# A change to a kernel

A Trainium2 kernel in Tile. Each change is traced through the code before it is run; then its result is given, and at the end why.

## The inputs

From the reference program:

~~~python
D_MODEL = 1024
BATCH = 1
SEQ = 512
DEPTH = 2
DEC_BATCH = 8
DEC_SEQ = 4
PAST_LEN = 2048
PAGE_SIZE = 128
HEAD_DIM = 64
SWA_Q_HEADS = 8
SWA_KV_HEADS = 2
SWA_GROUP = SWA_Q_HEADS // SWA_KV_HEADS
WINDOW = 128
ROPE_THETA = 10000.0
GLA_HEADS = 4
GLA_DK = 64
GLA_DV = 128
GLA_LOWRANK = 16
GLA_GATE_TEMP = 16.0
GLA_CHUNK = 64
MEM_LEN = 256
XA_HEADS = 4
XA_HEAD_DIM = 128
XA_W = XA_HEADS * XA_HEAD_DIM
D_FF = 2816
EPS = 1e-6
SWA_Q_W = SWA_Q_HEADS * HEAD_DIM
SWA_KV_W = SWA_KV_HEADS * HEAD_DIM
GLA_K_W = GLA_HEADS * GLA_DK
GLA_V_W = GLA_HEADS * GLA_DV
MIX_W = SWA_Q_W + GLA_V_W
_IN_WIDTHS = (SWA_Q_W, SWA_KV_W, SWA_KV_W, GLA_K_W, GLA_K_W, GLA_V_W, GLA_V_W, GLA_LOWRANK)
IN_W = sum(_IN_WIDTHS)
IN_SPLITS = tuple(int(s) for s in np.cumsum(_IN_WIDTHS)[:-1])
kernel_name = "hymba_swa_gla_macaron_memxattn_step"
~~~

The reference program's inputs, by name, type and shape:

~~~text
x_prompt: float32 [1, 512, 1024]
x_sample: float32 [8, 4, 1024]
cache_swa_k: float32 [2, 8, 128, 2, 64]
cache_swa_v: float32 [2, 8, 128, 2, 64]
state_gla: float32 [2, 8, 4, 64, 128]
cache_mem_k: float32 [2, 8, 256, 4, 128]
cache_mem_v: float32 [2, 8, 256, 4, 128]
mem_prompt: float32 [1, 256, 1024]
ffn1_norm: float32 [2, 1024]
ffn1_wg: float32 [2, 1024, 2816]
ffn1_wu: float32 [2, 1024, 2816]
ffn1_wd: float32 [2, 2816, 1024]
mix_norm: float32 [2, 1024]
w_in: float32 [2, 1024, 2320]
swa_q_norm: float32 [2, 64]
swa_k_norm: float32 [2, 64]
swa_sinks: float32 [2, 8]
gla_w_gate: float32 [2, 16, 256]
gla_b_gate: float32 [2, 256]
gla_out_norm: float32 [2, 128]
w_out: float32 [2, 1024, 1024]
xa_norm: float32 [2, 1024]
mem_norm: float32 [2, 1024]
xa_wq: float32 [2, 1024, 512]
xa_wk: float32 [2, 1024, 512]
xa_wv: float32 [2, 1024, 512]
xa_q_norm: float32 [2, 128]
xa_k_norm: float32 [2, 128]
xa_wo: float32 [2, 512, 1024]
ffn2_norm: float32 [2, 1024]
ffn2_wg: float32 [2, 1024, 2816]
ffn2_wu: float32 [2, 1024, 2816]
ffn2_wd: float32 [2, 2816, 1024]
~~~

## The kernel

This version passes the check below. Parts that the changes do not touch are left out, as marked.

~~~python
from contextlib import ExitStack
import concourse.bass as bass
import concourse.tile as tile
from concourse import mybir
from concourse._compat import with_exitstack
F32 = mybir.dt.float32
F32R = mybir.dt.float32r
U32 = mybir.dt.uint32
AF = mybir.ActivationFunctionType
ALU = mybir.AluOpType
AX = mybir.AxisListType
PSUM = bass.MemoryType.PSUM
L = 2
D = 1024
KB = 8
T = 512
NB = 8
NT = 4
S = NB * NT
N = T + S
HN = N // 2
FF = 22
CHUNKS = [2, 4, 4, 4, 4, 4]
MEM = 256
SL_GU1, SL_DN1, SL_IN, SL_OUT = 0, 44, 66, 84
SL_XK, SL_XV, SL_XQ, SL_XO = 92, 96, 100, 104
SL_GU2, SL_DN2, NSL = 108, 152, 174
C_G1, C_GM, C_GX, C_G2, C_GMEM = 0, 8, 16, 24, 32
C_QN, C_KN, C_ON, C_XQN, C_XKN, C_BG, C_SK, C_SKS, NC = 40, 41, 42, 43, 44, 45, 47, 55, 56
K_COS, K_SIN, K_RST, K_ID = 0, 544, 1088, 1632
K_MC, K_MP, K_NEG, K_SMP, K_BAT = 1760, 1888, 2016, 2144, 2464
K_SUM, K_ROW, K_HQ, K_HX, M_PRV, M_GLA, M_GLS, K_END = 2472, 2536, 2792, 2800, 2804, 2932, 3060, 3092
TOK = (0, 128, 256, 384, N - 128)
# ... lines 34 to 59 left out
):
    nc = tc.nc
    act, dve, pe, pool = nc.scalar, nc.vector, nc.tensor, nc.gpsimd
    cst = ctx.enter_context(tc.tile_pool(name="cst", bufs=1))
    bigp = ctx.enter_context(tc.tile_pool(name="big", bufs=9))
    wp = ctx.enter_context(tc.tile_pool(name="w", bufs=1))
    tp = ctx.enter_context(tc.tile_pool(name="tmp", bufs=1))
    chp = ctx.enter_context(tc.tile_pool(name="cache", bufs=3))
    lay = ctx.enter_context(tc.tile_pool(name="lay", bufs=1))
    smp = ctx.enter_context(tc.tile_pool(name="sm", bufs=4))
    pm = ctx.enter_context(tc.tile_pool(name="pm", bufs=2, space=PSUM))
    pa = ctx.enter_context(tc.tile_pool(name="pa", bufs=4, space=PSUM))
    def big(dt=F32):
        return bigp.tile([128, 4, N], dt, tag="big", name="big")
    BUFS = {"z": 3, "u": 6, "s": 4, "pt": 4, "r": 2}
    def tmp(tag, dt=F32):
        return tp.tile([128, N], dt, tag=tag, bufs=BUFS[tag], name=tag)
    def cache():
        return chp.tile([128, 1024], F32, tag="cache", name="cache")
    def psm():
        return pm.tile([128, 2, 512], F32, tag="pm", name="pm")
    def psa():
        return pa.tile([128, 512], F32, tag="pa", name="pa")
    def hv(t):
        return t.rearrange("p (a n) -> p a n", a=2)
    def load(l, i):
        raw = wp.tile([128, 1024], F32, tag="raw", bufs=3, name="raw")
        nc.sync.dma_start(out=raw, in_=wts[l, i])
        return raw
    xt = [cst.tile([128, N], F32, name=f"x{m}") for m in range(KB)]
    col = cst.tile([128, L, NC], F32, name="col")
    nc.sync.dma_start(out=col, in_=cols)
    for m in range(2):
        nc.sync.dma_start(out=xt[m], in_=x0[:, m, :])
    ready = load(0, SL_GU1)
    for m in range(2, KB):
        nc.sync.dma_start(out=xt[m], in_=x0[:, m, :])
    ready = [ready, load(0, SL_GU1 + 1)]
    kc = cst.tile([128, K_END], F32, name="kc")
    nc.sync.dma_start(out=kc, in_=consts)
    km = kc.bitcast(U32)
    eps = cst.tile([128, 1], F32, name="eps")
    dve.memset(eps, 1e-6)
    nsink = cst.tile([128, L, 9], F32, name="nsink")
    dve.tensor_scalar(out=nsink, in0=col[:, :, C_SK:C_SK + 9], scalar1=-1.0, scalar2=None, op0=ALU.mult)
    cos, sin, rst = kc[:, K_COS:K_COS + N], kc[:, K_SIN:K_SIN + N], kc[:, K_RST:K_RST + N]
    ident = kc[:, K_ID:K_ID + 128]
    ones = cst.tile([128, 128], F32, name="ones")
    pool.memset(ones, 1.0)
    sum_q, sum_x = (kc[:, K_SUM + 32 * i:K_SUM + 32 * i + 32] for i in range(2))
    sum_k, one = sum_q[:, 0:2], ones[:, 0:1]
    neg = kc[:, K_NEG:K_NEG + 128]
    qbd = cst.tile([128, NB, 32], F32, name="qbd")
    pool.memset(qbd, 0.0)
    gbd = cst.tile([128, 2, N], F32, name="gbd")
    pool.memset(gbd, 0.0)
    am = [cst.tile([128, 4, 128], F32, name=f"am{i}") for i in range(2)]
    for a in am:
        pool.memset(a, 0.0)
    ams = cst.tile([32, 4, 32], F32, name="ams")
    pool.memset(ams, 0.0)
    AHEAD = 1
    made, order = [], []
    for l in range(L):
        def ffn_order(gu, dn):
            f, d = 0, dn
            for c, n in enumerate(CHUNKS):
                order.extend((l, gu + 2 * f + i) for i in range(2 * n))
                f += n
                if c:
                    order.extend((l, d + i) for i in range(CHUNKS[c - 1]))
                    d += CHUNKS[c - 1]
            order.extend((l, d + i) for i in range(CHUNKS[-1]))
        ffn_order(SL_GU1, SL_DN1)
        order.extend((l, SL_IN + i) for i in (2, 3, 0, 1, *range(4, 18)))
        order.extend((l, SL_OUT + i) for i in (4, 5, 6, 7, 0, 1, 2, 3))
        for s in (SL_XK, SL_XQ, SL_XV, SL_XO):
            order.extend((l, s + i) for i in range(4))
        ffn_order(SL_GU2, SL_DN2)
    def weights(l, i):
        while order and len(made) <= AHEAD:
            made.append((order[0], *parts(*order.pop(0))))
        slab, hi, lo = made.pop(0)
        assert slab == (l, i)
        return hi, lo
    def parts(l, i):
        raw = ready.pop(0) if ready else load(l, i)
        hi = wp.tile([128, 1024], F32R, tag="hi", bufs=2, name="hi")
        lo = wp.tile([128, 1024], F32R, tag="lo", bufs=2, name="lo")
        act.copy(out=hi, in_=raw)
        dve.tensor_tensor(out=lo, in0=raw, in1=hi.bitcast(F32), op=ALU.subtract)
        return hi, lo
    def split(src, hi, lo):
        act.copy(out=hi, in_=src)
        dve.tensor_tensor(out=lo, in0=src, in1=hi.bitcast(F32), op=ALU.subtract)
    def product(ps, terms, first=False):
        if first:
            steps = [q for wh, wl, xh, xl in terms for q in ((wh, xh), (wh, xl), (wl, xh))]
        else:
            steps = [q for wh, _, xh, xl in terms for q in ((wh, xh), (wh, xl))]
            steps += [(wl, xh) for _, wl, xh, _ in terms]
        for i, (w, x) in enumerate(steps):
            for h in range(2):
                pe.matmul(
                    ps[:, h, :HN], w, x[:, h * HN:(h + 1) * HN], start=i == 0, stop=i == len(steps) - 1
                )
    def rows(n=5):
        return smp.tile([128, 2, n, 1], F32, tag="rows", bufs=3, name="rows")
    def by_token(ps, c, sq, cols):
        for b, t in enumerate(TOK):
            pe.matmul(ps[:, b, c:c + cols.shape[1]], sq[:, t:t + 128], cols, start=True, stop=True)
    def roots(rt, ps, inv):
        act.activation(out=rt[:, 0], in_=ps, func=AF.Sqrt, scale=inv, bias=eps)
        dve.reciprocal(out=rt[:, 0], in_=rt[:, 0])
        dve.tensor_tensor(out=rt[:, 1], in0=rt[:, 0], in1=rt[:, 0], op=ALU.mult)
    def inverse(parts, rt, inv, w, scale):
        n = rt.shape[2]
        v = smp.tile([128, 5, 8], F32, tag="inv", bufs=4, name="inv")[:, 0:n, 0:w]
        for b, ps in parts:
            e = b + ps.shape[1]
            vb = v[:, b:e]
            if len(ps.shape) == 4:
                vb = vb.rearrange("p b (j e) -> p b j e", e=ps.shape[3])
            r2 = rt[:, 1, b:e]
            if len(ps.shape) == 4:
                r2 = r2.unsqueeze(3)
            dve.tensor_tensor(out=vb, in0=ps, in1=r2.to_broadcast(list(ps.shape)), op=ALU.mult)
        act.activation(out=v, in_=v, func=AF.Sqrt, scale=inv, bias=eps)
        dve.reciprocal(out=v, in_=v)
        dve.scalar_tensor_tensor(
            out=v, in0=v, scalar=scale, in1=rt[:, 0].to_broadcast([128, n, w]), op0=ALU.mult, op1=ALU.mult
        )
        return v
    def row_sums(sqs, sel):
        comp = tmp("z")
        for s in halves():
            ps = psa()
            for j, sq in enumerate(sqs):
                pe.matmul(
                    ps[32 * j:32 * j + 32, :HN], sel, sq[:, s], start=True, stop=True, tile_position=(0, 32 * j)
                )
            act.copy(out=comp[:, s], in_=ps[:, :HN])
        out = [(0, psa().rearrange("p (b j c) -> p b j c", b=4, j=4)), (4, psa()[:, 0:128].rearrange("p (b j c) -> p b j c", b=1, j=4))]
        for b, t in enumerate(TOK):
            pe.transpose(out[b // 4][1][:, b % 4].rearrange("p j c -> p (j c)"), comp[:, t:t + 128], ident)
        return out
    def by_row(v, w, mask):
        ps = psa()[:, 0:2 * w].rearrange("p (g h) -> p g h", g=2)
        for g in range(2):
            pe.matmul(
                ps[:, g, :], kc[:, K_ROW + 128 * g:K_ROW + 128 * g + 128], v[:, 4, 0:w], start=True, stop=True
            )
        f = smp.tile([128, 2, 9], F32, tag="byrow", bufs=2, name="byrow")
        dve.tensor_tensor(
            out=f[:, :, 0:w], in0=ps, in1=kc[:, mask:mask + w].unsqueeze(1).to_broadcast([128, 2, w]), op=ALU.mult
        )
        dve.tensor_reduce(out=f[:, :, 8:9], in_=f[:, :, 0:w], axis=AX.X, op=ALU.add)
        return f[:, :, 8]
    def spread_tokens(ps, tail, v):
        for b in range(4):
            pe.transpose(ps[:, b * 128:b * 128 + 128], v[:, b].to_broadcast([128, 128]), ident)
        pe.matmul(tail, v[:, 4].to_broadcast([128, 128]), ident[:, 96:128], start=True, stop=True)
    class Normed:
        def __init__(self, g):
            self.g = g
            self.hi, self.lo = [big(F32R), big(F32R)], [big(F32R), big(F32R)]
            self.acc = tmp("u")
            self.r = tmp("r")
            self.rt = rows()
        def operands(self, m):
            g = self.g[:, m:m + 1]
            hi, lo = self.hi[m // 4][:, m % 4, :], self.lo[m // 4][:, m % 4, :]
            act.activation(out=hi, in_=xt[m], func=AF.Copy, scale=g)
            dve.scalar_tensor_tensor(
                out=lo, in0=xt[m], scalar=g, in1=hi.bitcast(F32), op0=ALU.mult, op1=ALU.subtract
            )
        def squares(self, m):
            if m == 0:
                act.activation(out=self.acc, in_=xt[m], func=AF.Square)
            else:
                sq = tmp("u")
                act.activation(out=sq, in_=xt[m], func=AF.Square)
                dve.tensor_tensor(out=self.acc, in0=self.acc, in1=sq, op=ALU.add)
            if m == KB - 1:
                ps = psa()[:, 0:5].rearrange("p (b h) -> p b h", b=5)
                by_token(ps, 0, self.acc, one)
                roots(self.rt, ps, 1.0 / D)
                r = self.rt[:, 0, :, 0:1]
                ps, tail = psa(), psa()
                spread_tokens(ps, tail[:, 0:S], r)
                act.copy(out=self.r[:, 0:T], in_=ps)
                act.copy(out=self.r[:, T:N], in_=tail[:, 0:S])
        def block(self, m):
            if m < KB - 2:
                self.operands(m)
                self.squares(m)
            else:
                self.squares(m)
                self.operands(m)
        def terms(self, hi, lo):
            out = []
            for k in range(KB):
                c = slice(k * 128, k * 128 + 128)
                out.append((hi[:, c], lo[:, c], self.hi[k // 4][:, k % 4, :], self.lo[k // 4][:, k % 4, :]))
            return out
        def scaled(self, ps, dst):
            dve.tensor_tensor(out=hv(dst), in0=ps[:, :, :HN], in1=hv(self.r), op=ALU.mult)
    def residual(ps, m, scale, nxt):
        x = xt[m]
        if scale == 1.0:
            dve.tensor_tensor(out=hv(x), in0=ps[:, :, :HN], in1=hv(x), op=ALU.add)
        else:
            dve.scalar_tensor_tensor(
                out=hv(x), in0=ps[:, :, :HN], scalar=scale, in1=hv(x), op0=ALU.mult, op1=ALU.add
            )
        if nxt is not None:
            nxt.block(m)
    def halves():
        return [slice(0, HN), slice(HN, N)]
    def taken(ps, g, dst):
        sq = tmp("u")
        act.activation(out=hv(dst), in_=ps[:, :, :HN], func=AF.Copy, scale=g)
        act.activation(out=hv(sq), in_=ps[:, :, :HN], func=AF.Square)
        return sq
    def ffn(l, nx, gu, dn, nxt, late=False, aside=None):
        def up(f, hh, hl):
            g, u = psm(), psm()
            hi, lo = weights(l, gu + 2 * f)
            if late and f == 0:
                for m in range(KB):
                    nx.squares(m)
            product(g, nx.terms(hi, lo))
            hi, lo = weights(l, gu + 2 * f + 1)
            product(u, nx.terms(hi, lo))
            t = tmp("z")
            nx.scaled(g, t)
            act.activation(out=t, in_=t, func=AF.Silu)
            v = tmp("u")
            dve.tensor_tensor(out=hv(v), in0=u[:, :, :HN], in1=hv(t), op=ALU.mult)
            dve.tensor_tensor(out=v, in0=v, in1=nx.r, op=ALU.mult)
            split(v, hh, hl)
        sl = [0]
        def down(n, hh, hl, last):
            per = 8 // n
            for q in range(KB // per):
                hi, lo = weights(l, dn + sl[0])
                sl[0] += 1
                for i in range(per):
                    ps = psm()
                    product(ps, [
                        (hi[:, (f * per + i) * 128:(f * per + i + 1) * 128],
                         lo[:, (f * per + i) * 128:(f * per + i + 1) * 128], hh[:, f, :], hl[:, f, :])
                        for f in range(n)
                    ])
                    residual(ps, q * per + i, 0.5, last)
        prev, f0 = None, 0
        for n in CHUNKS:
            hh, hl = big(F32R), big(F32R)
            for i in range(n):
                up(f0 + i, hh[:, i, :], hl[:, i, :])
            f0 += n
            if prev is not None:
                down(*prev, None)
            prev = (n, hh, hl)
            if aside is not None and f0 == 10:
                aside()
        down(*prev, nxt)
    def swa_scores(l, n, kv, qt, kt, fq):
        sink, ns = col[:, l, C_SK + 4 * kv:C_SK + 4 * kv + 4], nsink[:, l, 4 * kv:4 * kv + 4]
        q0 = n * 128
        rows = slice(64 * kv, 64 * kv + 64)
        s = tmp("s")[:, :512].rearrange("p (j k) -> p j k", j=4)
        prev = km[:, M_PRV:M_PRV + 128].unsqueeze(1).to_broadcast([128, 4, 128])
        if n == 0:
            ps = psm()[:, 0].rearrange("p (j k) -> p j k", j=4)
            for j in range(4):
                pe.matmul(ps[:, j, :], qt[rows, j, 0:128], kt[rows, 0:128], start=True, stop=True)
            act.copy(out=s, in_=ps)
            dve.copy_predicated(out=s, mask=prev, data=neg.unsqueeze(1).to_broadcast([128, 4, 128]))
        else:
            ps = psm().rearrange("p a (j k) -> p (a j) k", j=2)
            for j in range(4):
                pe.matmul(ps[:, j, :], qt[rows, j, q0:q0 + 128], kt[rows, q0 - 128:q0 + 128], start=True, stop=True)
            act.copy(out=s, in_=ps[:, :, 128:256])
            dve.copy_predicated(out=s, mask=prev, data=ps[:, :, 0:128])
        sm = smp.tile([128, 4, 4], F32, tag="sm", name="sm")
# ... lines 346 to 350 left out
        for j in range(4):
            act.activation(
                out=s[:, j, :], in_=s[:, j, :], func=AF.Exp, scale=f[:, j:j + 1], bias=nm[:, j:j + 1],
                accum_out=su[:, j:j + 1],
            )
        dve.tensor_tensor(out=es, in0=nm, in1=sink, op=ALU.add)
        act.activation(out=es, in_=es, func=AF.Exp)
        dve.tensor_tensor(out=su, in0=su, in1=es, op=ALU.add)
        dve.reciprocal(out=su, in_=su)
        dve.tensor_tensor(out=s, in0=s, in1=su.unsqueeze(2).to_broadcast([128, 4, 128]), op=ALU.mult)
# ... lines 361 to 363 left out
        out = []
        for m in (K_MC, K_MP)[:1 if n == 0 else 2]:
            out.append(tmp("pt")[:, :512])
            dve.tensor_tensor(
                out=out[-1].rearrange("p (j k) -> p j k", j=4), in0=pt,
# ... lines 369 to 371 left out
    def swa_values(n, pts, vtok, ah, al):
        o = psa()
        for kv in range(2):
            rows = slice(64 * kv, 64 * kv + 64)
            for i, p in enumerate(pts[kv]):
                pe.matmul(o[rows, :], vtok[:, n - i, rows], p, start=i == 0, stop=i == len(pts[kv]) - 1)
        q = slice(n * 128, n * 128 + 128)
        split(o.rearrange("p (j k) -> p j k", j=4), ah[:, :, q], al[:, :, q])
    def swa_sample(l, qt, kt, fq, vs, ah, al):
# ... lines 381 to 385 left out
        for kv in range(2):
            rows = slice(64 * kv, 64 * kv + 64)
            act.copy(
                out=qbd[rows, :, 16 * kv:16 * kv + 16].rearrange("p b (j t) -> p j b t", j=4),
                in_=qt[rows, :, T:N].rearrange("p j (b t) -> p j b t", t=NT),
            )
        ps = psa()[:, :320].rearrange("p (g k) -> p g k", g=2)
        for b in range(NB):
            r = slice(32 * (b % 4), 32 * (b % 4) + 32)
            pe.matmul(
                ps[r, b // 4, 0:128], qbd[:, b, :], kch[:, b * 128:b * 128 + 128], start=True, stop=True,
                tile_position=(0, 32 * (b % 4)),
            )
        for g in range(2):
# ... lines 400 to 402 left out
            )
        s = tmp("s")[:, :320].rearrange("p (g k) -> p g k", g=2)
        dve.tensor_tensor(
            out=s, in0=ps, in1=kc[:, K_SMP:K_SMP + 320].rearrange("p (g k) -> p g k", g=2), op=ALU.add
        )
        sm = smp.tile([128, 4, 4], F32, tag="sm", name="sm")
        nm, es, su = sm[:, 0, 0:2], sm[:, 1, 0:2], sm[:, 2, 0:2]
        dve.tensor_reduce(out=es, in_=s, axis=AX.X, op=ALU.max)
        dve.scalar_tensor_tensor(out=nm, in0=es, scalar=-1.0, in1=f, op0=ALU.mult, op1=ALU.mult)
        dve.tensor_scalar(out=nm, in0=nm, scalar1=nsink[:, l, 8:9], scalar2=None, op0=ALU.min)
        for g in range(2):
            act.activation(
                out=s[:, g, :], in_=s[:, g, :], func=AF.Exp, scale=f[:, g:g + 1], bias=nm[:, g:g + 1],
                accum_out=su[:, g:g + 1],
            )
        act.activation(out=es, in_=nm, func=AF.Exp, bias=col[:, l, C_SKS:C_SKS + 1])
        dve.tensor_tensor(out=su, in0=su, in1=es, op=ALU.add)
        dve.reciprocal(out=su, in_=su)
        dve.tensor_tensor(out=s, in0=s, in1=su.unsqueeze(2).to_broadcast([128, 2, 160]), op=ALU.mult)
        pt = psa()
        for g in range(2):
            pe.transpose(pt[:, g * 128:g * 128 + 128], s[:, g, 0:128], ident)
            pe.transpose(pt[0:32, 256 + g * 128:256 + g * 128 + 128], s[:, g, 128:160], ident)
        pts = tmp("pt")
        act.copy(out=pts[:, 0:256], in_=pt[:, 0:256])
        act.copy(out=pts[0:32, 256:512], in_=pt[0:32, 256:512])
        o = psa()
        pe.matmul(o[:, 0:256], vs, pts[0:32, 256:512], start=True, stop=False)
        for b in range(NB):
            pe.matmul(
                o[:, 32 * b:32 * b + 32], vch[:, b * 128:b * 128 + 128], pts[:, 32 * b:32 * b + 32],
                start=False, stop=b == NB - 1,
            )
        ov = o[:, 0:256].rearrange("p (b v j t) -> p v j b t", b=NB, v=2, j=4)
        for kv in range(2):
            rows = slice(64 * kv, 64 * kv + 64)
            split(
                ov[rows, kv],
# ... lines 441 to 443 left out
    def mixer(l, nx, nxt):
        nc.sync.dma_start(out=o_ks[l, :, 0:124, :], in_=ck[l, :, 4:128, :])
        nc.sync.dma_start(out=o_vs[l, :, 0:124, :], in_=cv[l, :, 4:128, :])
        wl = lay.tile([128, KB, 32], F32, tag="wlr", name="wlr")
        nc.sync.dma_start(out=wl, in_=wlr[l])
        wg = lay.tile([128, 256], F32, tag="w1", name="wgate")
# ... lines 450 to 453 left out
        def raw_block(i):
            hi, lo = weights(l, SL_IN + i)
            ps = psm()
            product(ps, nx.terms(hi, lo))
            return ps
        def block(i, dst):
            nx.scaled(raw_block(i), dst)
        qk = big()
        q_t, k_t = [qk[:, 0, :], qk[:, 1, :]], [qk[:, 2, :], qk[:, 3, :]]
        ktok = lay.tile([128, 4, 256], F32, tag="ktok", name="ktok")
        kst = lay.tile([32, 256], F32, tag="w1", name="kst")
        ends = lay.tile([128, 2, 16], F32, tag="ends", name="ends")
        for i in range(2):
            block(2 + i, k_t[i])
        zl = tmp("z")
        for h in range(2):
            ps = psa()
            for i in range(2):
                for g in range(4):
                    pe.matmul(
                        ps[32 * g:32 * g + 32, :HN], wl[:, 2 * g + i, :], xt[2 * g + i][:, h * HN:(h + 1) * HN],
                        start=(i == 0), stop=(i == 1), tile_position=(0, 32 * g),
                    )
            s = slice(h * HN, (h + 1) * HN)
            dve.tensor_tensor(out=zl[:, s], in0=ps[:, :HN], in1=nx.r[:, s], op=ALU.mult)
        cum = []
        for i in range(2):
            bg = col[:, l, C_BG + i:C_BG + i + 1]
            e, la = tmp("u"), tmp("z")
            for s in halves():
                ps = psa()[:, :HN]
                pe.matmul(ps, wg[:, i * 128:i * 128 + 128], zl[:, s], start=True, stop=True)
                act.activation(out=e[:, s], in_=ps, func=AF.Abs, bias=bg)
                dve.tensor_scalar(out=la[:, s], in0=ps, scalar1=bg, scalar2=0.0, op0=ALU.add, op1=ALU.min)
            act.activation(out=e, in_=e, func=AF.Exp, scale=-1.0)
            act.activation(out=e, in_=e, func=AF.Ln, bias=1.0)
            dve.tensor_tensor(out=la, in0=la, in1=e, op=ALU.subtract)
            c = lay.tile([128, N], F32, tag=f"cum{i}", name="cum")
            dve.tensor_tensor_scan(out=c, data0=rst, data1=la, initial=0.0, op0=ALU.mult, op1=ALU.add)
            cum.append(c)
        for i in range(2):
# ... lines 495 to 497 left out
        vgs = lay.tile([32, 4, 128], F32, tag="vgs", name="vgs")
        for h in range(4):
            z = tmp("z")
            block(4 + h, z)
            ps = psa()
# ... lines 503 to 508 left out
        for i in range(2):
            e = tmp("u")
            act.activation(out=e, in_=cum[i], func=AF.Exp, scale=1.0 / 16)
            dve.scalar_tensor_tensor(out=q_t[i], in0=q_t[i], scalar=0.125, in1=e, op0=ALU.mult, op1=ALU.mult)
        for i in range(2):
            e, d = tmp("u"), tmp("u")
            c = cum[i]
            cp, cs = c[:, 0:T].rearrange("p (c t) -> p c t", t=64), c[:, T:N].rearrange("p (c t) -> p c t", t=NT)
# ... lines 517 to 523 left out
            )
            act.activation(out=d, in_=d, func=AF.Exp, scale=-1.0 / 16)
            act.activation(out=ends[:, i, 0:8].unsqueeze(2), in_=cp[:, :, 63:64], func=AF.Exp, scale=1.0 / 16)
            act.activation(out=ends[:, i, 8:16].unsqueeze(2), in_=cs[:, :, NT - 1:NT], func=AF.Exp, scale=1.0 / 16)
            dve.tensor_tensor(out=d, in0=d, in1=k_t[i], op=ALU.mult)
# ... lines 529 to 539 left out
        def normed(os, c0):
            sm = smp.tile([128, 4, 4], F32, tag="sm", name="sm")
# ... lines 542 to 560 left out
        def gla_prompt(n, st):
# ... lines 562 to 573 left out
            for c in range(2):
# ... lines 575 to 583 left out
                new = smp.tile([128, 2, 128], F32, tag="state", bufs=3, name="state")
# ... lines 585 to 614 left out
        def gla_sample():
# ... lines 616 to 651 left out
            sm = smp.tile([128, 4, 4], F32, tag="sm", name="sm")
# ... lines 653 to 664 left out
        def gla_states(st0):
            osv = o_ss[l].rearrange("b (i h) d v -> (h d) b i v", i=2)
            for b in range(0, NB, 2):
                up = psa().rearrange("p (b i v) -> p b i v", b=2, i=2)
                for e in range(2):
                    kdm = smp.tile([32, 256], F32, tag="kdm", bufs=1, name="kdm")
# ... lines 671 to 688 left out
        kt = lay.tile([128, N], F32, tag="kt", name="kt")
        qt = big()
        sqs = []
        def rotated(i):
# ... lines 693 to 695 left out
            if i == 0:
# ... lines 697 to 705 left out
                pe.matmul(tail, kb[:, 4, :], ident[:, 96:128], start=True, stop=True)
            else:
                sqs.append(sq)
            t = tmp("z")
            for p in range(4):
                nc.sync.dma_start(out=t[32 * p:32 * p + 32, :], in_=dst[32 * (p ^ 1):32 * (p ^ 1) + 32, :])
            dve.tensor_tensor(out=t, in0=t, in1=sin, op=ALU.mult)
            dve.tensor_tensor(out=dst, in0=dst, in1=cos, op=ALU.mult)
            dve.tensor_tensor(out=dst, in0=dst, in1=t, op=ALU.add)
            if i == 0:
                dve.tensor_tensor(out=kt[:, 0:T], in0=kt[:, 0:T], in1=ks, op=ALU.mult)
                dve.tensor_tensor(out=kt[:, T:N], in0=kt[:, T:N], in1=tail, op=ALU.mult)
        st = None
        for i in range(5):
            rotated(i)
# ... lines 721 to 726 left out
        def gated(h):
            z = tmp("z")
            block(14 + h, z)
            act.activation(out=z, in_=z, func=AF.Silu)
            dve.tensor_tensor(out=bt[:, h, :], in0=z, in1=bt[:, h, :], op=ALU.mult)
        vt = tmp("z")
        block(13, vt)
        gated(0)
        vtok = lay.tile([128, 4, 128], F32, tag="vtok", name="vtok")
        ps = psa()
# ... lines 737 to 739 left out
        ps = psa()
        pe.transpose(ps[0:32, 0:128], vt[:, T:N], ident)
        pe.transpose(ps[0:32, 128:256], kt[:, T:N], ident)
        vks = lay.tile([32, 256], F32, tag="vks", name="vks")
# ... lines 744 to 759 left out
        def output(half, q, hh, hl, last):
            hi, lo = weights(l, SL_OUT + 4 * half + q)
            for i in range(2):
                ps = psm()
                product(ps, [
                    (hi[:, (2 * k + i) * 128:(2 * k + i + 1) * 128],
                     lo[:, (2 * k + i) * 128:(2 * k + i + 1) * 128], hh[:, k, :], hl[:, k, :])
                    for k in range(4)
                ])
                residual(ps, 2 * q + i, 1.0, last)
        def output_b(q):
            output(1, q, bh, bl, None)
        output_b(0)
        swa_sample(l, qt, kt, fq, vks[:, 0:128], ah, al)
        for q in range(1, 4):
            output_b(q)
        for q in range(4):
            output(0, q, ah, al, nxt)
    mrt = cst.tile([128, 2, 2, 1], F32, name="mrt")
    def memory_rows():
        acc = tmp("z")[:, 0:MEM]
        for q in range(2):
            mt = cache().rearrange("p (k s) -> p k s", k=4)
            nc.sync.dma_start(out=mt, in_=mem[:, 4 * q:4 * q + 4, :])
            act.activation(out=mt, in_=mt, func=AF.Square)
            a2 = acc if q == 0 else tmp("u")[:, 0:MEM]
            dve.tensor_reduce(out=a2, in_=mt.rearrange("p k s -> p s k"), axis=AX.X, op=ALU.add)
            if q:
                dve.tensor_tensor(out=acc, in0=acc, in1=a2, op=ALU.add)
        ps = psa()[:, 0:2].rearrange("p (c h) -> p c h", c=2)
        for c in range(2):
            pe.matmul(ps[:, c, :], acc[:, c * 128:c * 128 + 128], one, start=True, stop=True)
        roots(mrt, ps, 1.0 / D)
    def memory_keys(l):
# ... lines 794 to 796 left out
        mh, ml = mhl
        ps = psm()
        pk = ps.rearrange("p a (b s) -> p (a b) s", b=2)
        for q in range(2):
            mt = cache().rearrange("p (k s) -> p k s", k=4)
            nc.sync.dma_start(out=mt, in_=mem[:, 4 * q:4 * q + 4, :])
            for i in range(4):
                k = 4 * q + i
                g = col[:, l, C_GMEM + k:C_GMEM + k + 1]
                act.activation(out=mh[:, k, :], in_=mt[:, i, :], func=AF.Copy, scale=g)
                dve.scalar_tensor_tensor(
                    out=ml[:, k, :], in0=mt[:, i, :], scalar=g, in1=mh[:, k, :].bitcast(F32),
                    op0=ALU.mult, op1=ALU.subtract,
                )
                if k % 2 == 0:
                    hi, lo = weights(l, SL_XK + k // 2)
                for a in range(3):
                    st, sp = k == 0 and a == 0, k == KB - 1 and a == 2
                    w, x = (hi, hi, lo)[a], (mh, ml, mh)[a]
                    for h in range(4):
                        o = 512 * (k % 2) + 128 * h
                        pe.matmul(
                            pk[:, h, :], w[:, o:o + 128], x[:, k, :], start=st and h % 2 == 0, stop=sp and h % 2 == 1
                        )
        act.activation(out=mk, in_=pk, func=AF.Copy, scale=col[:, l, C_XKN:C_XKN + 1])
        sqs = psa()[:, 0:8].rearrange("p (c h) -> p c h", c=2)
        for h in range(4):
            sq = tmp("u")[:, 0:MEM]
            act.activation(out=sq, in_=pk[:, h, :], func=AF.Square)
            for c in range(2):
# ... lines 827 to 838 left out
    def memory_values(l, kv, mhl):
        mh, ml = mhl
        mv = kv[:, 1024:2048].rearrange("p (c w) -> p c w", c=2)
        pv = psm()
        for k in range(KB):
            if k % 2 == 0:
                hi, lo = weights(l, SL_XV + k // 2)
            o = slice(512 * (k % 2), 512 * (k % 2) + 512)
            for a in range(3):
                st, sp = k == 0 and a == 0, k == KB - 1 and a == 2
                w, x = (hi, lo, hi)[a], (mh, mh, ml)[a]
                for c in range(2):
                    pe.matmul(pv[:, c, :], x[:, k, c * 128:c * 128 + 128], w[:, o], start=st, stop=sp)
        for c in range(2):
            act.activation(out=mv[:, c, :], in_=pv[:, c, :], func=AF.Copy, scale=mrt[:, 0, c])
        nc.sync.dma_start(out=o_mv[l].rearrange("(c s) w -> s c w", c=2), in_=mv)
    XS = 128 ** -0.5
    def softmax(ps, n, dst, f):
        sm = smp.tile([128, 4, 4], F32, tag="sm", name="sm")
# ... lines 858 to 860 left out
        for e in range(n):
            act.activation(
                out=dst[e // 2][:, e % 2, :], in_=ps[:, e, :], func=AF.Exp, scale=f[:, e:e + 1], bias=nm[:, e:e + 1],
                accum_out=su[:, e:e + 1],
            )
        dve.reciprocal(out=su, in_=su)
        for i, d in enumerate(dst):
            dve.tensor_tensor(
                out=d, in0=d, in1=su[:, 2 * i:2 * i + 2].unsqueeze(2).to_broadcast([128, 2, MEM]), op=ALU.mult
            )
    def turned(s):
        pt = psa()
        for e in range(2):
            for c in range(2):
                pe.transpose(pt[:, (2 * e + c) * 128:(2 * e + c + 1) * 128], s[:, e, c * 128:c * 128 + 128], ident)
        pts = tmp("pt")[:, 0:512]
        act.copy(out=pts, in_=pt)
        return pts
    def pair():
        return tmp("s")[:, 0:512].rearrange("p (e s) -> p e s", e=2)
    def cross(l, nx, nxt):
        kv, mhl = memory_keys(l)
# ... lines 883 to 886 left out
        for h in range(4):
            hi, lo = weights(l, SL_XQ + h)
            ps = psm()
            product(ps, nx.terms(hi, lo))
            sqs.append(taken(ps, col[:, l, C_XQN:C_XQN + 1], qn[:, h, :]))
        fq = inverse([(b, t[:, :, :, 0]) for b, t in row_sums(sqs, sum_x)], nx.rt, 1.0 / 128, 4, XS)
# ... lines 893 to 897 left out
        def streamed(src, **how):
            t = big().rearrange("p a b -> p (a b)")[:, 0:2048]
            t = t.rearrange("p (b u v) -> p b u v", b=2, **how)
            nc.sync.dma_start(out=t, in_=src)
            return t
        def scores(n):
            ps = psm().rearrange("p a (e s) -> p (a e) s", e=2)
            for h in range(4):
                pe.matmul(ps[:, h, :], qn[:, h, 128 * n:128 * n + 128], mk[:, h, :], start=True, stop=True)
            dst = [pair(), pair()]
            softmax(ps, 4, dst, fq[:, n, :])
            return dst
        def values(n, dst):
            o = psa()
            for hp in range(2):
                pts = turned(dst[hp])
                for e in range(2):
                    h = 2 * hp + e
                    for c in range(2):
                        pe.matmul(
                            o[:, h * 128:h * 128 + 128], mv[:, c, h * 128:h * 128 + 128],
                            pts[:, (2 * e + c) * 128:(2 * e + c + 1) * 128], start=c == 0, stop=c == 1,
                        )
            q = slice(128 * n, 128 * n + 128)
            split(o.rearrange("p (h t) -> p h t", h=4), oh[:, :, q], ol[:, :, q])
        def sample_scores():
            ps = psa().rearrange("p (g s) -> p g s", g=2)
            for b in range(NB):
                if b % 2 == 0:
                    kt = streamed(cmk_t[l, b // 2], u=4)
                r = slice(32 * (b % 4), 32 * (b % 4) + 32)
                for h in range(4):
                    pe.matmul(
                        ps[r, b // 4, :], xbd[:, h, b, :], kt[:, b % 2, h, :], start=h == 0, stop=h == 3,
                        tile_position=(0, 32 * (b % 4)),
                    )
            ss = tmp("z")[:, 0:512].rearrange("p (e s) -> p e s", e=2)
            softmax(ps, 2, [ss], by_row(fq, 4, K_HX))
            return ss
        def sample_values(g, pts):
            o = psa()
            for e in range(4):
                b = 4 * g + e
                if b % 2 == 0:
                    vt = streamed(cmv[l, b:b + 2].rearrange("b (c s) w -> s b c w", c=2), u=2)
                r = slice(32 * e, 32 * e + 32)
                for c in range(2):
                    pe.matmul(
                        o[r, :], pts[:, (2 * g + c) * 128 + 32 * e:(2 * g + c) * 128 + 32 * e + 32],
                        vt[:, b % 2, c, :], start=c == 0, stop=c == 1, tile_position=(0, 32 * e),
                    )
            ob = tmp("s")[:, 0:512]
            act.copy(out=ob, in_=o)
            ot = psa().rearrange("p (h b c) -> p h b c", h=4, b=4)
            for h in range(4):
                pe.transpose(ot[:, h].rearrange("p b c -> p (b c)"), ob[:, h * 128:h * 128 + 128], ident)
            for h in range(4):
                d = slice(T + 16 * g, T + 16 * g + 16)
                split(
                    ot[:, h, :, 4 * h:4 * h + 4],
                    oh[:, h, d].rearrange("p (b t) -> p b t", t=NT),
                    ol[:, h, d].rearrange("p (b t) -> p b t", t=NT),
                )
        ps0 = scores(0)
        ss = sample_scores()
        oh, ol = big(F32R), big(F32R)
        ps1 = scores(1)
        values(0, ps0)
        ps2 = scores(2)
        values(1, ps1)
        pts = turned(ss)
        sample_values(0, pts)
        ps3 = scores(3)
        values(2, ps2)
        sample_values(1, pts)
        values(3, ps3)
        for q in range(4):
            hi, lo = weights(l, SL_XO + q)
            for i in range(2):
                ps = psm()
                product(ps, [
                    (hi[:, (2 * k + i) * 128:(2 * k + i + 1) * 128],
                     lo[:, (2 * k + i) * 128:(2 * k + i + 1) * 128], oh[:, k, :], ol[:, k, :])
                    for k in range(4)
                ])
                residual(ps, 2 * q + i, 1.0, nxt)
    nx = Normed(col[:, 0, C_G1:C_G1 + KB])
    for m in range(KB):
        nx.operands(m)
    for l in range(L):
        nm = Normed(col[:, l, C_GM:C_GM + KB])
        ffn(l, nx, SL_GU1, SL_DN1, nm, late=l == 0, aside=memory_rows if l == 0 else None)
        nq = Normed(col[:, l, C_GX:C_GX + KB])
        mixer(l, nm, nq)
        n2 = Normed(col[:, l, C_G2:C_G2 + KB])
        cross(l, nq, n2)
        nx = Normed(col[:, l + 1, C_G1:C_G1 + KB]) if l + 1 < L else None
        ffn(l, n2, SL_GU2, SL_DN2, nx)
    for m in range(KB):
        nc.sync.dma_start(out=o_x[:, m, :], in_=xt[m])
_OUTS = [
    (128, KB, N), (L, 128, 128), (L, 128, 128), (L, 4, 64, 128), (L, 128, 4, MEM), (L, MEM, 512),
    (L, NB, 128, 128), (L, NB, 128, 128), (L, NB, 4, 64, 128),
]
def _constants(np):
    half = 32
    inv = (10000.0 ** (-np.arange(half) / half)).astype(np.float32)
    pos = np.concatenate([np.arange(T), np.tile(2048 + np.arange(NT), NB)]).astype(np.float32)
    ang = (inv[:, None] * pos[None, :]).astype(np.float64)
    c, s = np.cos(ang), np.sin(ang)
    k = np.zeros((128, K_END), np.float32)
    k[:, K_COS:K_COS + N] = np.concatenate([c, c, c, c])
    k[:, K_SIN:K_SIN + N] = np.concatenate([-s, s, -s, s])
    tok = np.arange(N)
    k[:, K_RST:K_RST + N] = np.where(tok < T, tok % 64 != 0, (tok - T) % NT != 0)
    k[:, K_ID:K_ID + 128] = np.eye(128)
    p = np.arange(128)
    for e in range(2):
        k[64 * e:64 * e + 64, K_SUM + e] = 1.0
    k[:, K_SUM + 32] = 1.0
    r = p % 32
    for h in range(8):
        k[:, K_HQ + h] = (r // 16 == h % 2) & (r % 16 // 4 == h // 2)
    for h in range(4):
        k[:, K_HX + h] = r // 4 == h
    for b in range(NB):
        for t in range(NT):
            k[96 + NT * b + t, K_ROW + 128 * (b // 4):K_ROW + 128 * (b // 4) + 128] = (p // 32 == b % 4) & (p % NT == t)
    k[:, K_MC:K_MC + 128] = p[:, None] <= p[None, :]
    k[:, K_MP:K_MP + 128] = p[:, None] > p[None, :]
    k[:, K_NEG:K_NEG + 128] = -1e30
    r, b4 = p % 32 % NT, p // 32
    for g in range(2):
        o = K_SMP + 160 * g
        k[:, o:o + 128] = np.where(p[None, :] > r[:, None], 0.0, -1e30)
        n = np.arange(S)
        ok = (n[None, :] // NT == 4 * g + b4[:, None]) & (n[None, :] % NT <= r[:, None])
        k[:, o + 128:o + 160] = np.where(ok, 0.0, -1e30)
    k[:S, K_BAT:K_BAT + NB] = np.arange(S)[:, None] // NT == np.arange(NB)[None, :]
    k[:, M_PRV:M_PRV + 128] = p[None, :] > p[:, None]
    k[:, M_GLA:M_GLA + 128] = (p[:, None] // 64 == p[None, :] // 64) & (p[:, None] <= p[None, :])
    n = np.arange(S)
    k[:S, M_GLS:M_GLS + S] = (n[:, None] // NT == n[None, :] // NT) & (n[:, None] <= n[None, :])
    return k
def _arrays(np, x):
# ... lines 1043 to 1051 left out
    def by_rows(w):
        return w.reshape(w.shape[0] // 128, 128, w.shape[1])
    def wide(w):
        return by_rows(w).reshape(KB, 128, -1, 128).transpose(2, 1, 0, 3).reshape(-1, 128, 1024)
    def deep(w):
        n = w.shape[0] // 128
        return by_rows(w).reshape(n, 128, n, -1).transpose(2, 1, 0, 3).reshape(n, 128, 1024)
    slabs = np.empty((L, NSL, 128, 1024), f)
    for l in range(L):
# ... lines 1061 to 1071 left out
        for o, name in ((SL_XK, "xa_wk"), (SL_XV, "xa_wv")):
            slabs[l, o:o + 4] = x[name][l].reshape(4, 2, 128, 512).transpose(0, 2, 1, 3).reshape(4, 128, 1024)
        slabs[l, SL_XQ:SL_XO] = wide(x["xa_wq"][l])
        slabs[l, SL_XO:SL_GU2] = deep(x["xa_wo"][l])
    out["wts"] = slabs
    wlr = np.zeros((L, 128, KB, 32), f)
    wlr[:, :, :, 0:16] = x["w_in"][:, :, 2304:2320].reshape(L, KB, 128, 16).transpose(0, 2, 1, 3)
    out["wlr"] = wlr
    wgate = np.zeros((L, 4, 32, 256), f)
    wgate[:, :, 0:16, :] = x["gla_w_gate"][:, None]
    out["wgate"] = wgate.reshape(L, 128, 256)
    cols = np.empty((128, L, NC), f)
# ... lines 1084 to 1090 left out
    cols[:, :, C_BG:C_BG + 2] = x["gla_b_gate"].reshape(L, 2, 128).transpose(2, 0, 1)
    cols[:, :, C_SK:C_SK + 8] = x["swa_sinks"][None]
    cols[:, :, C_SKS] = np.tile(np.repeat(x["swa_sinks"], NT, axis=1), (1, 4)).T
    out["cols"] = cols
# ... lines 1095 to 1103 left out
def kernel(**inputs):
# ... lines 1105 to 1108 left out
    from concourse.bass_utils import run_bass_kernel_spmd as _run
    nc = _bacc.Bacc("TRN2", target_bir_lowering=False, num_devices=1, dynamic_dma_scratch_size=1024)
    arrays, args = {}, []
    for name, a in _arrays(_np, {k: _np.asarray(v) for k, v in inputs.items()}).items():
        a = _np.ascontiguousarray(a)
        arrays[f"in_{name}_dram"] = a
        args.append(nc.dram_tensor(f"in_{name}_dram", a.shape, _mybir.dt.from_np(a.dtype), kind="ExternalInput").ap())
    for i, shape in enumerate(_OUTS):
        args.append(nc.dram_tensor(f"out_{i}_dram", shape, _mybir.dt.float32, kind="ExternalOutput").ap())
    with _tile.TileContext(nc, schedule_with_timeline_sim=True) as tc:
        decoder_kernel(tc, *args)
    r = _run(nc, [arrays], core_ids=[0])
    y, kp, vp, sp, mk, mv, ks, vs, ss = (r.results[0][f"out_{i}_dram"] for i in range(len(_OUTS)))
    y = y.transpose(2, 1, 0).reshape(N, D)
    return (
# ... lines 1124 to 1135 left out
~~~

## The check

Each version is built for the chip and then run in the instruction-level simulator with its race detector on. The run must end, and the outputs must be finite and agree with the reference within bounds. A version can fail by a data race, a semaphore race, a deadlock, NaN or inf, wrong values, a read of memory that it has not written, or a refusal by the build. The simulator fills memory that was never written with NaN and refuses most reads of bytes that still belong to an earlier tile. Tile gives a tile its slot at its first write; tiles of one tag take their slots in the order in which the code first writes them, while other ready work may be reordered; a deadlock over slots is found when the kernel is built.

## Change 1, to the kernel above

~~~diff
--- before.py
+++ after.py
@@ -152,17 +152,16 @@
     def split(src, hi, lo):
         act.copy(out=hi, in_=src)
         dve.tensor_tensor(out=lo, in0=src, in1=hi.bitcast(F32), op=ALU.subtract)
-    def product(ps, terms, first=False):
+    def product(ps, terms, first=False, cuts=None):
         if first:
             steps = [q for wh, wl, xh, xl in terms for q in ((wh, xh), (wh, xl), (wl, xh))]
         else:
             steps = [q for wh, _, xh, xl in terms for q in ((wh, xh), (wh, xl))]
             steps += [(wl, xh) for _, wl, xh, _ in terms]
         for i, (w, x) in enumerate(steps):
-            for h in range(2):
-                pe.matmul(
-                    ps[:, h, :HN], w, x[:, h * HN:(h + 1) * HN], start=i == 0, stop=i == len(steps) - 1
-                )
+            for h, s in enumerate(cuts or halves()):
+                if s is not None:
+                    pe.matmul(ps[:, h, :s.stop - s.start], w, x[:, s], start=i == 0, stop=i == len(steps) - 1)
     def rows(n=5):
         return smp.tile([128, 2, n, 1], F32, tag="rows", bufs=3, name="rows")
     def by_token(ps, c, sq, cols):
@@ -264,14 +263,16 @@
             return out
         def scaled(self, ps, dst):
             dve.tensor_tensor(out=hv(dst), in0=ps[:, :, :HN], in1=hv(self.r), op=ALU.mult)
-    def residual(ps, m, scale, nxt):
-        x = xt[m]
-        if scale == 1.0:
-            dve.tensor_tensor(out=hv(x), in0=ps[:, :, :HN], in1=hv(x), op=ALU.add)
+    def residual(ps, m, scale, nxt, cuts=None):
+        if cuts is None:
+            parts = [(hv(xt[m]), ps[:, :, :HN])]
         else:
-            dve.scalar_tensor_tensor(
-                out=hv(x), in0=ps[:, :, :HN], scalar=scale, in1=hv(x), op0=ALU.mult, op1=ALU.add
-            )
+            parts = [(xt[m][:, s], ps[:, h, :s.stop - s.start]) for h, s in enumerate(cuts)]
+        for x, p in parts:
+            if scale == 1.0:
+                dve.tensor_tensor(out=x, in0=p, in1=x, op=ALU.add)
+            else:
+                dve.scalar_tensor_tensor(out=x, in0=p, scalar=scale, in1=x, op0=ALU.mult, op1=ALU.add)
         if nxt is not None:
             nxt.block(m)
     def halves():
@@ -946,7 +947,7 @@
                         o[r, :], pts[:, (2 * g + c) * 128 + 32 * e:(2 * g + c) * 128 + 32 * e + 32],
                         vt[:, b % 2, c, :], start=c == 0, stop=c == 1, tile_position=(0, 32 * e),
                     )
-            ob = tmp("s")[:, 0:512]
+            ob = tmp("z")[:, 0:512]
             act.copy(out=ob, in_=o)
             ot = psa().rearrange("p (h b c) -> p h b c", h=4, b=4)
             for h in range(4):
@@ -958,6 +959,13 @@
                     oh[:, h, d].rearrange("p (b t) -> p b t", t=NT),
                     ol[:, h, d].rearrange("p (b t) -> p b t", t=NT),
                 )
+        def terms(w, i):
+            hi, lo = w
+            return [
+                (hi[:, (2 * k + i) * 128:(2 * k + i + 1) * 128],
+                 lo[:, (2 * k + i) * 128:(2 * k + i + 1) * 128], oh[:, k, :], ol[:, k, :])
+                for k in range(4)
+            ]
         ps0 = scores(0)
         ss = sample_scores()
         oh, ol = big(F32R), big(F32R)
@@ -965,21 +973,25 @@
         values(0, ps0)
         ps2 = scores(2)
         values(1, ps1)
+        ps3 = scores(3)
         pts = turned(ss)
         sample_values(0, pts)
-        ps3 = scores(3)
         values(2, ps2)
         sample_values(1, pts)
+        w = weights(l, SL_XO)
+        early = [psm(), psm()]
+        a, b = slice(0, 256), slice(256, N)
+        for i in range(2):
+            product(early[i], terms(w, i), cuts=(a, None))
         values(3, ps3)
-        for q in range(4):
-            hi, lo = weights(l, SL_XO + q)
+        for i in range(2):
+            product(early[i], terms(w, i), cuts=(None, b))
+            residual(early[i], i, 1.0, nxt, cuts=(a, b))
+        for q in range(1, 4):
+            w = weights(l, SL_XO + q)
             for i in range(2):
                 ps = psm()
-                product(ps, [
-                    (hi[:, (2 * k + i) * 128:(2 * k + i + 1) * 128],
-                     lo[:, (2 * k + i) * 128:(2 * k + i + 1) * 128], oh[:, k, :], ol[:, k, :])
-                    for k in range(4)
-                ])
+                product(ps, terms(w, i))
                 residual(ps, 2 * q + i, 1.0, nxt)
     nx = Normed(col[:, 0, C_G1:C_G1 + KB])
     for m in range(KB):
~~~

### Trace

1. The diff, hunk by hunk.
 - `product` gains `cuts`. Each step loops over `cuts or halves()`, skips `None`, and writes `ps[:, h, :s.stop - s.start]` from `x[:, s]`.
 - `residual` gains `cuts`. It builds a local `parts` list of one or two (x, psum) pairs, then adds.
 - `sample_values`: `ob` moves from tag "s" (4 slots) to tag "z" (3 slots).
 - A local `terms(w, i)` is added in `cross`, reading `oh` and `ol`.
 - `ps3 = scores(3)` moves ahead of `turned(ss)` and `sample_values(0, pts)`.
 - The output projection for q = 0 is split. `early` takes two `psm()` tiles; columns 0:256 are multiplied before `values(3, ps3)`, and 256:544 after. q = 1..3 use `terms`.

2. Default path of `product`. Does it still write what it wrote? `halves()` gives `slice(0, HN)` and `slice(HN, N)` with HN = 272. h = 0 writes `ps[:, 0, :272]` from columns 0:272, and h = 1 writes `ps[:, 1, :272]` from 272:544. The operands and the start/stop flags match the old ones. `halves` is defined below `product`, but the first call to `product` is in `up`, reached from the main loop after every definition has run. The default path is identical.

3. Default path of `residual`. `parts = [(hv(xt[m]), ps[:, :, :HN])]` gives one trip with the former operands. The name `parts` is also the weight builder, but the assignment is local to `residual`, which does not call that builder; `weights` looks up the outer name. Closed by scope.

4. Cut path of `product`, with a = slice(0, 256) and b = slice(256, 544). There are four terms, so 8 + 4 = 12 steps.
 - First call, `(a, None)`: h = 0 writes `ps[:, 0, :256]` twelve times, start at i = 0, stop at i = 11; h = 1 is skipped.
 - Second call, `(None, b)`: h = 1 writes `ps[:, 1, :288]`, with its own start at i = 0.
 - A `psm` tile is [128, 2, 512] F32, 2 KiB per h, so h = 0 and h = 1 are separate banks. Could the second start clear bits the first sum still needs? The Trainium skill on PSUM confines the clear to the 2 KiB bank holding the output; besides, bank 0's group has already stopped. Both widths are below 512. No accumulation is disturbed.

5. Cut path of `residual(early[i], i, 1.0, nxt, cuts=(a, b))`.
 - Trip 0: `xt[m][:, 0:256]` with `ps[:, 0, :256]`. Trip 1: `xt[m][:, 256:544]` with `ps[:, 1, :288]`. Every column of x is covered once, and each column read from PSUM was written in step 4; columns 256..511 of bank 0 and 288..511 of bank 1 are not read.
 - Each DVE add has one PSUM input and one SBUF input, F32 and element-aligned, and its output exactly overlays in1. The operands are legal.
 - `nxt.block(m)` reads all of `xt[m]` after both adds; Tile tracks those reads against the writes.

6. Are the `oh`, `ol` columns written before each product reads them? Order in the new code: values(0) writes 0:128, values(1) writes 128:256, sample_values(0) writes 512:528, values(2) writes 256:384, sample_values(1) writes 528:544; then product a over 0:256; then values(3) writes 384:512; then product b over 256:544. For a, all four heads k of 0:256 come from `split` in `values`, whose destination is `oh[:, :, q]`, all heads. For b, 256:384, 384:512 and 512:544 are all written. values(3) writes columns that a does not read. No NaN fill reaches a matmul.

7. PSUM slots. `pm` has two slots and `early` takes both. Is a third `psm` wanted before either is freed? Between the first product a and `residual(early[1], ...)` the code runs only `values(3, ps3)`, whose PSUM comes from `psa()` (in `turned` and `o`). `nxt.block` for m = 0 and 1 takes no PSUM, since `psa` appears only at m == KB - 1. The next `psm()` is in q = 1, after both residuals. Before that, early[0] and early[1] wait for the slots of scores(2) and scores(3); these are freed by their softmax readers, which need no later `pm` tile. `pm` drains.

8. `pa` has four slots. values(3) needs `o` and one `turned` tile at a time; sample_values needs `o`, then `ot`. Each is freed by a copy or split that depends on nothing held in `pm`. No cycle with step 7.

9. Tag "s", four slots. scores(n) takes two through `pair()`: ps0 two, ps1 two, ps2 after values(0) frees two, ps3 after values(1) frees two. At that point ps2 and ps3 fill all four. Would `ob` have been stuck? sample_values(0) now precedes values(2) with all four held, so an "s" tile first written there would wait on values(2). That is why `ob` is now "z", and the new order never asks for a fifth "s".

10. Tag "z", three slots. `ss` takes one; it is last read by `turned(ss)`, before the first `ob`. `comp` from `row_sums` is finished by its transposes, well before. The two `ob` tiles therefore need at most two more. Each `ob` is freed by four transposes into `ot`. The next "z" is in the following `ffn`, after them. Shape is [128, 544], sliced 0:512, the same as under "s".

11. Tag "pt", four slots. `pts` from `ss` lives across values(2), which takes two more, and is released after sample_values(1). values(3) then takes two. At most three are live at once if taken in code order, and no wait points forward.

12. Weights. Is the retained `w` overwritten before product b? With AHEAD = 1, `weights(l, SL_XO)` leaves slab XO0 returned and XO1 made: two slots of "hi" and two of "lo". XO2 is built by the call for q = 1, which stands after both b products, so its `act.copy` into XO0's slot waits for those reads. The order list expects XO0, XO1, XO2, XO3, and the new calls are `SL_XO`, then `SL_XO + q` for q = 1, 2, 3; the assert holds. `weights` is called once for q = 0, not twice.

13. Tag "big". First writes keep their order: the `streamed` tiles of sample_scores, `oh`/`ol`, the `streamed` tiles of sample_values, then n2's operands in `nxt.block(0)`. Moving scores(3) earlier only lets `qn` finish sooner. Part of `cross` is left out, but this order rests on printed lines.

14. Names. `a`, `b`, `w` and `early` become locals of `cross`; the nested functions use their own loop variables of those names. `nx.terms` is an attribute, so the local `terms` does not hide it. Slices of `w` are `(2k + i) * 128` up to 1024, as before.

15. `scores(3)` moved: it reads `qn[:, h, 384:512]`, `mk` and `fq[:, 3, :]`, all formed before scores(0). Softmax's unseen lines 858–860 act on an "sm" tile; four slots serve the unchanged sequence of five calls.

16. Weighing. The riskiest access is product b with `start` on bank 1 of a tile whose bank 0 already holds a finished sum, while `early` occupies all of `pm`. It closes by `ps[:, h, ...]` selecting separate banks and by `values` using only `psa`. The forecast is that the version runs to the end with the same sums regrouped only by column.

Verdict before the run: it passes the check (chance of passing: 94 in 100).

### Result

The version passed the check.

## Why change 1 passed

A near version deadlocked:

~~~text
DeadlockException: Deadlock detected!
Tile hi_7540 (needed by I-7542, InstTensorCopy from kernel.py::149) is waiting for a slot of tag 'hi' (without tag= or offset=, a tile's tag is its name) of pool 'w' (bufs=2); all of that tag's slots are held by hi_7157, hi_7447.
Tile raw_7771 (needed by I-7772, InstDMACopy from kernel.py::87) is waiting for a slot of tag 'raw' (without tag= or offset=, a tile's tag is its name) of pool 'w' (bufs=3); all of that tag's slots are held by raw_7538, raw_7606, raw_7674.
[cut]
~~~

From that version to this one:

~~~diff
--- before.py
+++ after.py
@@ -948,5 +948,5 @@
                         vt[:, b % 2, c, :], start=c == 0, stop=c == 1, tile_position=(0, 32 * e),
                     )
-            ob = tmp("s")[:, 0:512]
+            ob = tmp("z")[:, 0:512]
             act.copy(out=ob, in_=o)
             ot = psa().rearrange("p (h b c) -> p h b c", h=4, b=4)
~~~

The tightest place is tag "s", which has four slots. `ps3 = scores(3)` now precedes `sample_values(0, pts)`, so the two pairs of `ps2` and `ps3` fill all four. `ob = tmp("z")[:, 0:512]` draws from a tag with three slots, and `ss` is last read by `turned(ss)` before the first `ob`.

The near version differs only in `tmp("s")`. There `ob` waits for a slot that `values(2, ps2)` must free. That call stands later in the code and cannot overtake: its `turned` tile has tag "pa", and the `ot` tile of `sample_values(0)` is first written earlier, by transposes that read `ob`. So `ob` waits on `values(2)`, which waits on `ot`, which waits on `ob`. The rule is the settled one that tiles of one tag are first written in code order; the slot counts come from the code.

The printed message names only tags "hi" and "raw" and is cut. Those are likely the weight tiles stalled behind this cycle, since the output products need `oh` and `ol`.

In the kernel before the change `scores(3)` followed `sample_values(0, pts)`, so the slots freed by `values(1, ps1)` were there for `ob`.

On a chip. No chip run of this version is shown, and a pass in the simulator leaves that open.

The trace in hindsight. The forecast was right. Step 9 decided it, with step 10 for the new tag: `ps2` and `ps3` fill four "s" slots, and "z" has room. Step 9 says only that an "s" tile "would wait on values(2)"; the link that makes the wait a cycle, the "pa" order of `ot` before the tiles of `values(2)`, is not in the trace. The pass settles the slot doubts of steps 7, 8 and 10 to 13 for the build. Steps 13 and 15 rested partly on left-out lines of `cross` and `softmax`.

To carry over. When a call that takes slots of a tag is moved ahead of other users of that tag, count the tiles live there, and check through every other tag's write order whether the releasing reader can still run before the tile that waits.
